# A change to a kernel

A Trainium2 kernel in Tile. Each change is traced through the code before it is run; then its result is given, and at the end why.

## The inputs

From the reference program:

~~~python
D_MODEL = 1024
BATCH = 1
SEQ = 512
DEPTH = 2
MIX_WIDTH = D_MODEL
POOL_WIDTH = MIX_WIDTH // 2
POOL_WINDOWS = (2, 4, 8, 16)
POOL_GROUPS = len(POOL_WINDOWS)
POOL_GC = POOL_WIDTH // POOL_GROUPS
N_HEADS = 4
QK_NOPE = 128
QK_ROPE = 64
V_HEAD = 128
QK_HEAD = QK_NOPE + QK_ROPE
MLA_WIDTH = N_HEADS * V_HEAD
Q_LORA = 384
KV_LORA = 256
ROPE_THETA = 10000.0
SOFTMAX_SCALE = 1.0 / math.sqrt(QK_HEAD)
Q_BLOCK = 128
IN_COLS = POOL_WIDTH + Q_LORA + KV_LORA + QK_ROPE
D_FF = 2816
N_SUBLAYERS = 3
EPS = 1e-6
DEPTH_2 = 1
CTX_LEN = 256
GRID_W = 64
MIX_WIDTH_2 = 2 * D_MODEL
SSD_DINNER = MIX_WIDTH_2 // 2
SSD_HEADDIM = 64
SSD_HEADS = SSD_DINNER // SSD_HEADDIM
SSD_GROUPS = 2
SSD_STATE = 64
SSD_CHUNK = 128
SSD_CONV_CH = SSD_DINNER + 2 * SSD_GROUPS * SSD_STATE
GDN_WIDTH = MIX_WIDTH_2 - SSD_DINNER
GDN_HEADDIM = 128
GDN_HEADS = GDN_WIDTH // GDN_HEADDIM
GDN_CHUNK = 64
GDN_CONV_CH = 3 * GDN_WIDTH
CONV_K = 5
N_DIR = 2
D_FF_2 = 4 * D_MODEL
IN_DIM = sum(IN_SIZES)
def setup_inputs(seed=0):
    out = dict(first_inputs(seed))
    for name, value in second_inputs(seed + 1).items():
        if name != "x":
            out[name + "_2"] = value
    return out
def setup_inputs(seed=0):
    import zlib
    import numpy as np
    out = dict(_drawn_inputs(seed))
    spreads = {}
    factors = {'q_a_norm': 8.0, 'kv_a_norm': 4.805, 'ssd_D_2': 25.635}
    for name, (base, spread) in spreads.items():
        noise = np.random.default_rng([zlib.crc32(name.encode()), seed]).standard_normal(out[name].shape)
        drawn = base * np.exp(spread * noise) if base else spread * noise
        out[name] = __import__('jax').numpy.asarray(drawn.astype(out[name].dtype))
    for name, factor in factors.items():
        out[name] = (out[name] * factor).astype(out[name].dtype)
    return out
~~~

## The kernel

This version passes the check below. Parts that the changes do not touch are left out, as marked.

~~~python
import math
from collections import deque
import numpy as np
import concourse.bass as bass
from concourse import mybir
F32 = mybir.dt.float32
F32R = mybir.dt.float32r
I32 = mybir.dt.int32
AF = mybir.ActivationFunctionType
ALU = mybir.AluOpType
AX = mybir.AxisListType
PSUM = bass.MemoryType.PSUM
P = 128
S = 512
D = 1024
DT = D // P
DEPTH = 2
F = 2816
QL, KVL, ROPE, NOPE, VH, NH = 384, 256, 64, 128, 128, 4
POOLW = 512
WINDOWS = (2, 4, 8, 16)
SM_SCALE = 1.0 / math.sqrt(NOPE + ROPE)
EPS = 1e-6
NEG = -1.0e30
C_ID, C_ONES, C_CAUS, C_FREQ, C_CNT = 0, 128, 256, 384, 385
C_TRI = C_CNT + 63 + 1
C_N = C_TRI + 2 * P
TC = 256
NCK = 6
CKL = 4
H = S // 2
HALVES = (slice(0, H), slice(H, S))
HD = 64
SW = 1024
XBC0, DT0, QKV0, GATE0, AB0 = 1024, 2304, 2336, 5408, 6432
ROW = 64
def const_table():
# ... lines 38 to 43 left out
    c[:, C_FREQ] = np.tile(inv.astype(np.float32), 4)
# ... lines 45 to 51 left out
class Builder:
    def __init__(self, tc, a):
        self.tc, self.nc, self.a = tc, tc.nc, a
        self.bg = deque()
        self.raw_w = 256
        self.psb = {}
        self.uid = 0
    def nm(self, s):
        self.uid += 1
        return f"{s}_{self.uid}"
    def tick(self, n=1):
        for _ in range(n):
            if self.bg:
                self.bg.popleft()()
    def drain(self):
        while self.bg:
            self.bg.popleft()()
    def t(self, pool, shape, tag, dt=F32, bufs=None):
        if bufs is None:
            return pool.tile(list(shape), dt, tag=tag, name=self.nm(tag))
        return pool.tile(list(shape), dt, tag=tag, name=self.nm(tag), bufs=bufs)
    def tmp(self, shape=(P, S), dt=F32, tag="tmp", bufs=None):
        return self.t(self.ptmp, shape, tag, dt, bufs)
    def ps(self, tag="mm"):
        pool = self.pmm if tag == "mm" else self.ptr if tag == "ptr" else self.pps
        return self.t(pool, (P, S), tag, bufs=self.psb.get(tag, 2))
    def load(self, nk, pieces, width=256):
        raw = self.t(self.praw, (P, 8, self.raw_w), "raw")
        c = 0
        for ap in pieces:
            n = ap.shape[-1]
            self.nc.sync.dma_start(out=raw[:, :nk, c:c + n], in_=ap)
            c += n
        return raw
    def w_tile(self):
        t = self.t(self.pw, (P, 2, 8, P), "w", F32R)
        return t[:, 0], t[:, 1]
    def split_w(self, raw, nk, c0, n=P):
        hi, lo = self.w_tile()
        src = raw[:, :nk, c0:c0 + n]
        self.nc.scalar.copy(out=hi[:, :nk, :n], in_=src)
        self.nc.vector.tensor_tensor(out=lo[:, :nk, :n], in0=src, in1=hi[:, :nk, :n].bitcast(F32), op=ALU.subtract)
        return hi, lo
    def mm3(self, out, ahi, alo, bhi, blo, start, stop):
        mm = self.nc.tensor.matmul
        mm(out=out, lhsT=ahi, rhs=bhi, start=start, stop=False)
        mm(out=out, lhsT=ahi, rhs=blo, start=False, stop=False)
        mm(out=out, lhsT=alo, rhs=bhi, start=False, stop=stop)
    def split(self, src, hi, lo):
        self.nc.scalar.copy(out=hi, in_=src)
        self.nc.vector.tensor_tensor(out=lo, in0=src, in1=hi.bitcast(F32), op=ALU.subtract)
    def sumsq(self, src, acc, first, scale=1.0):
        nc = self.nc
        if first:
            nc.scalar.activation(out=acc, in_=src, func=AF.Square, scale=scale)
        else:
            sq = self.tmp()[:, :src.shape[-1]]
            nc.scalar.activation(out=sq, in_=src, func=AF.Square, scale=scale)
            nc.vector.tensor_add(out=acc, in0=acc, in1=sq)
    def mean_cols(self, acc, tag):
        m = acc.shape[-1] // P
        ps = self.ps(tag)
        for i in range(m):
            self.nc.tensor.matmul(out=ps[:, i:i + 1], lhsT=acc[:, i * P:(i + 1) * P], rhs=self.one1, start=True, stop=True)
        return ps[:, :m]
    def small(self, m):
        return self.t(self.psm, (P, 8), "ms", bufs=4)[:, :m]
    def bcast_cols(self, r, tag):
        m = r.shape[-1]
        ps = self.ps(tag)
        for i in range(m):
            self.nc.tensor.matmul(out=ps[:, i * P:(i + 1) * P], lhsT=r[:, i:i + 1].to_broadcast((P, P)), rhs=self.ident, start=True, stop=True)
        return ps[:, :m * P]
    def rstd(self, acc, n, tag="nrm"):
        ps = self.mean_cols(acc, tag)
        m = self.small(ps.shape[-1])
        self.nc.vector.tensor_scalar(out=m, in0=ps, scalar1=1.0 / n, scalar2=EPS, op0=ALU.mult, op1=ALU.add)
        return self.bcast_cols(self.rsqrt(m), tag)
    def rstd2(self, acc, acc_g, n):
        nc = self.nc
        p1, p2 = self.mean_cols(acc, "nrm"), self.mean_cols(acc_g, "mod")
        k = p1.shape[-1]
        m = self.small(2 * k)
        nc.vector.tensor_scalar(out=m[:, :k], in0=p1, scalar1=1.0 / n, scalar2=EPS, op0=ALU.mult, op1=ALU.add)
        nc.vector.tensor_scalar(out=m[:, k:], in0=p2, scalar1=1.0 / n, scalar2=None, op0=ALU.mult)
        nc.vector.scalar_tensor_tensor(out=m[:, k:], in0=m[:, :k], scalar=EPS, in1=m[:, k:], op0=ALU.mult, op1=ALU.add)
        r = self.rsqrt(m)
        return r[:, :k], r[:, k:]
# ... lines 140 to 167 left out
    def new_acc(self):
        return self.t(self.pacc, (P, S), "acc")
# ... lines 170 to 178 left out
        ps = self.ps("mod")
# ... lines 180 to 200 left out
    def layer_par(self, l):
        a = self.a
        names = [("ada_b", 72), ("ffn1_norm", 8), ("mix_norm", 8), ("ffn2_norm", 8), ("q_a_norm", 3), ("kv_a_norm", 2), ("pool_scale", 4)]
        cols = self.transposed_rows([a[n][l].rearrange("(t p) -> t p", p=P) for n, _ in names], f"par{l}", self.p1)
        d, o = {}, 0
        for n, k in names:
            d[n] = cols[:, o:o + k]
            o += k
        return d
    def setup_late(self):
        self.par.append(self.layer_par(1))
        self.fin_norm = self.transposed_rows([self.a["final_norm"].rearrange("(t p) -> t p", p=P)], "fin_norm", self.p1)
        self.rope_tables()
        self.setup2()
    def load_x(self):
        nc, a = self.nc, self.a
        self.x = [self.t(self.px, (P, S), f"x{t}") for t in range(DT)]
        xr = a["x"][0].rearrange("(n p) d -> p n d", p=P)
        for h in range(2):
            raw = self.t(self.praw, (P, 8, 256), "raw").rearrange("p a b -> p (a b)").rearrange("p (n d) -> p n d", n=4)
            nc.sync.dma_start(out=raw, in_=xr[:, :, h * 512:(h + 1) * 512])
            for j in range(4):
                ps = self.ps()
                for n in range(4):
                    nc.tensor.transpose(ps[:, n * P:(n + 1) * P], raw[:, n, j * P:(j + 1) * P], self.ident)
                nc.scalar.copy(out=self.x[h * 4 + j], in_=ps)
    def mod_first(self, w, vec, j, out, bias):
        nc = self.nc
        raw = self.t(self.pw, (P, 2, 8, P), "w").rearrange("p a k n -> p (a k n)").rearrange("p (k n) -> p k n", k=8)
# ... lines 230 to 235 left out
        ps = self.ps("pg" if j % 2 else "pu")
# ... lines 237 to 243 left out
        nc.vector.tensor_add(out=out[:, 2 * j:2 * j + 2], in0=ps[:, :2], in1=bias[:, 2 * j:2 * j + 2])
    def mod_chunk(self, w, vec, j, out, bias, extra=None):
        nc = self.nc
        jobs = ([extra] if extra else []) + [(vec, out)]
# ... lines 248 to 264 left out
    def gscale(self, g, sc, name, pool=None):
        out = self.t(pool or self.pc, (P, 8), name)
        self.nc.vector.scalar_tensor_tensor(out=out, in0=sc, scalar=1.0, in1=g, op0=ALU.add, op1=ALU.mult)
        return out
    def half(self, g, name):
        out = self.t(self.p1, (P, 8), name)
        self.nc.vector.tensor_scalar(out=out, in0=g, scalar1=0.5, scalar2=None, op0=ALU.mult)
        return out
    def mods(self, l):
        w, par = self.a["ada_w"][l], self.par[l]
        m = self.t(self.p1, (P, 72), f"mod{l}")
        d = {}
        def sl(i):
            return m[:, 8 * i:8 * i + 8]
        def fin(i):
            r, k = divmod(i, 3)
            if k == 0:
                d[f"sh{r}"] = sl(i)
            elif k == 1:
                d[f"gs{r}"] = self.gscale(par[("ffn1_norm", "mix_norm", "ffn2_norm")[r]], sl(i), f"gs{l}{r}", self.p1)
            else:
                d[f"g{r}"] = sl(i) if r == 1 else self.half(sl(i), f"hg{l}{r}")
        for j in range(36):
            def work(j=j):
                (self.mod_first if l == 0 and j < 8 else self.mod_chunk)(w, self.c_act, j, m, par["ada_b"])
                if j % 4 == 3:
                    fin(j // 4)
            self.bg.append(work)
        return d
    def gemm(self, items, act, halves):
        xh, xl = act
        for c in (HALVES if halves else (slice(0, S),)):
            for ps, wh, wl, nk in items:
                for k in range(nk):
                    self.mm3(ps[:, c], wh[:, k, :], wl[:, k, :], xh[:, k, c], xl[:, k, c], k == 0, k == nk - 1)
# ... lines 300 to 337 left out
    def ffn(self, wg, wu, wd, hm, g, gain=None):
# ... lines 339 to 342 left out
        with self.tc.tile_pool(name=self.nm("ffn"), bufs=2, reuse_waits="tile") as pool:
# ... lines 344 to 384 left out
    def rope(self, ps, out):
        nc = self.nc
        tmp = self.tmp()
        for q in range(4):
            o = q ^ 1
            nc.vector.tensor_mul(out=tmp[q * 32:(q + 1) * 32, :], in0=ps[o * 32:(o + 1) * 32, :], in1=self.sin[q * 32:(q + 1) * 32, :])
        nc.vector.tensor_mul(out=out, in0=ps, in1=self.cos)
        nc.vector.tensor_add(out=out, in0=out, in1=tmp)
    def mixer1(self, l, hm, g):
# ... lines 394 to 398 left out
        DH = NOPE + ROPE
        acc_out = self.new_acc()
        o1, o2, o3 = POOLW, POOLW + QL, POOLW + QL + KVL
        with self.tc.tile_pool(name=self.nm("mix"), bufs=1, reuse_waits="tile") as pool:
            nbuf = dict(f=5, c=10, q=10, u=1, win=3, kr=1)
            def row(tag, dt=F32, w=S):
                return self.t(pool, (P, 16 + S if tag in ("u", "win") else S), tag, dt, bufs=nbuf[tag])[:, :w]
            def proj(specs, halves):
                items = []
                for ps, raw, c0 in specs:
                    items.append((ps, *self.split_w(raw, 8, c0), 8))
                self.gemm(items, hm, halves)
# ... lines 411 to 421 left out
            def lora_norm(f, gcol):
                acc, out = self.tmp(), []
                for j, f_ in enumerate(f):
                    self.sumsq(f_, acc, j == 0)
                r = self.rstd(acc, len(f) * P)
                for j, f_ in enumerate(f):
                    hi, lo = row("c", F32R), row("c", F32R)
                    nc.vector.scalar_tensor_tensor(out=f_, in0=f_, scalar=gcol[:, j:j + 1], in1=r, op0=ALU.mult, op1=ALU.mult)
                    self.split(f_, hi, lo)
                    out.append((hi, lo))
                return out
# ... lines 433 to 456 left out
            def feat(act, raw, c0):
                nk = len(act)
                wh, wl = self.split_w(raw, nk, c0)
                ps = self.ps("pg")
                for k in range(nk):
                    self.mm3(ps, wh[:, k, :], wl[:, k, :], act[k][0], act[k][1], k == 0, k == nk - 1)
                return ps
            qn, kn, qr, v = [], [], [], []
            def queries(hp):
                rq = self.load(3, [wq[:, :, (2 * hp + i) * DH:(2 * hp + i) * DH + NOPE] for i in range(2)])
                rr = self.load(3, [wq[:, :, (2 * hp + i) * DH + NOPE:(2 * hp + i + 1) * DH] for i in range(2)])
                rk = self.load(2, [wkv[:, :, (2 * hp + i) * 256:(2 * hp + i) * 256 + NOPE] for i in range(2)])
                for i in range(2):
                    qn.append(row("q"))
                    nc.scalar.copy(out=qn[-1], in_=feat(cq, rq, i * P))
                    kn.append(row("q"))
                    nc.scalar.copy(out=kn[-1], in_=feat(ckv, rk, i * P))
                qr.append(row("q"))
                self.rope(feat(cq, rr, 0), qr[-1])
# ... lines 476 to 558 left out
        def rows(ap):
            return ap.rearrange("(t p) -> t p", p=P)
# ... lines 561 to 597 left out
            def work(j=j):
                self.mod_chunk(w, self.c2[:, 0:8], j, m, p2["b_mod_2"], (self.c2[:, 8:16], mc) if j < 8 else None)
                if j == 7:
                    d["sh1"], d["sh1c"] = m[:, 0:8], mc[:, 0:8]
                    d["gs1"] = self.gscale(p2["norm1_g_2"], m[:, 8:16], "gs2_1")
                    d["gs1c"] = self.gscale(p2["norm1_g_2"], mc[:, 8:16], "gs2_1c")
                    for n in range(TC // P):
                        self.bg.insert(3 * n + 1, lambda n=n: self.ctx_rows(n, d))
                if j == 23:
                    d["g1"], d["sh2"], d["g2"] = m[:, 16:24], m[:, 24:32], m[:, 40:48]
                    d["gs2"] = self.gscale(p2["norm2_g_2"], m[:, 32:40], "gs2_2")
# ... lines 609 to 623 left out
    def big(self, tag):
        return self.t(self.pm if tag in ("cvP", "E") else self.pF, (P, NCK * P), tag, bufs=2 if tag in ("cvP", "E1", "R1") else 1)
    def silu_half(self, u, tag):
        nc = self.nc
        t = self.big(tag)[:, :u.shape[-1]]
        nc.scalar.activation(out=t, in_=u, func=AF.Tanh)
        nc.vector.scalar_tensor_tensor(out=u, in0=t, scalar=1.0, in1=u, op0=ALU.add, op1=ALU.mult)
# ... lines 631 to 634 left out
        ss = self.small(3)
# ... lines 636 to 650 left out
    def load_ctx(self):
        hi, lo = [self.t(self.phc, (P, DT, TC), tag, F32R) for tag in ("ch", "cl")]
        for t0, m in ((0, 3), (3, 3), (6, 2)):
            h = self.big("E1" if t0 else "cvS")[:, :m * TC].rearrange("p (t s) -> p t s", t=m)
            self.nc.sync.dma_start(out=h, in_=self.hc_d[:, t0:t0 + m, :])
            self.split(h, hi[:, t0:t0 + m, :], lo[:, t0:t0 + m, :])
        return hi, lo
    def proj2(self, raw, c0, act, n):
        wh, wl = raw if isinstance(raw, tuple) else self.split_w(raw, 8, c0)
        ps = self.ps()
        for k in range(8):
            self.mm3(ps[:, :n], wh[:, k, :], wl[:, k, :], act[0][:, k, :], act[1][:, k, :], k == 0, k == 7)
        return ps
    def proj_silu(self, raw, hm, t):
        nc = self.nc
        ps = self.proj2(raw, 0, hm, S)
        nc.scalar.activation(out=t, in_=ps, func=AF.Tanh, scale=0.5)
        nc.vector.scalar_tensor_tensor(out=t, in0=t, scalar=1.0, in1=ps, op0=ALU.add, op1=ALU.mult)
        return t
    def conv_silu(self, w, raw, c0, hm, hc, tag, etag):
        nc = self.nc
        taps, bias = w
# ... lines 673 to 676 left out
        for act, ln, off in ((hm, S, 0), (hc, TC, S)):
# ... lines 678 to 682 left out
            pv = pad.rearrange("p (r c) -> p r c", r=rows)
            nc.scalar.copy(out=pv[:, :, 2:2 + wid], in_=ps[:, :ln].rearrange("p (r c) -> p r c", r=rows))
            o = u[:, off:off + ln]
            if bias is None:
                nc.scalar.activation(out=o, in_=ps[:, :ln], func=AF.Copy, scale=taps[2])
            else:
                nc.scalar.activation(out=o, in_=ps[:, :ln], func=AF.Identity, scale=taps[2], bias=bias)
            ov = o.rearrange("p (r c) -> p r c", r=rows)
            for k in (0, 1, 3, 4):
# ... lines 692 to 694 left out
    def tok_major(self, src, nck, tag="ptr"):
        out = []
        for c0 in range(0, nck, 4):
            m = min(4, nck - c0)
            ps = self.ps(tag)
            for i in range(m):
                self.nc.tensor.transpose(ps[:, i * P:(i + 1) * P], src[:, (c0 + i) * P:(c0 + i + 1) * P], self.ident)
            out.append((ps[:, :m * P].rearrange("p (n f) -> p n f", f=P), c0, m))
        return out
    def bc(self, cols):
        return cols.unsqueeze(2).to_broadcast((P, cols.shape[1], P))
    def gates(self, hm, hc):
# ... lines 707 to 710 left out
        for o, c, n in ((0, 0, 16), (16, 32, 8), (24, 48, 8)):
            for d in range(2):
                src = raw[:, :, c + d * n:c + (d + 1) * n]
                sl = slice(d * 32 + o, d * 32 + o + n)
                nc.scalar.copy(out=wh[:, :, sl], in_=src)
                nc.vector.tensor_tensor(out=wl[:, :, sl], in0=src, in1=wh[:, :, sl].bitcast(F32), op=ALU.subtract)
        gr = self.big("cvP")
        for act, off, n in ((hc, S, TC), (hm, 0, S)):
            ps = self.ps()
            for k in range(8):
                self.mm3(ps[:64, :n], wh[:, k, :64], wl[:, k, :64], act[0][:, k, :], act[1][:, k, :], k == 0, k == 7)
            nc.scalar.copy(out=gr[:64, off:off + n], in_=ps[:64, :n])
        ps = self.ps("pst")
        for n in range(NCK):
            nc.tensor.transpose(ps[:, n * 64:(n + 1) * 64], gr[:64, n * P:(n + 1) * P], self.ident[:64, :64])
        N = NCK * 64
        def sm(tag, pool=self.pgt):
            return self.t(pool, (P, NCK, 64), tag)
        def tm():
            return self.t(self.pB, (P, S), "Sd", bufs=4)[:, :N].rearrange("p (n c) -> p n c", c=64)
        def tm2():
            return self.t(self.pV, (P, CKL, 2, HD), "xd", bufs=2).rearrange("p n h d -> p (n h d)")[:, :N].rearrange("p (n c) -> p n c", c=64)
        def full(t_):
            return t_.rearrange("p n c -> p (n c)")
        def rowb(t_):
            return t_.unsqueeze(1).to_broadcast((P, NCK, 64))
        x, t1, t2, t3 = tm(), tm(), tm(), tm()
        nc.vector.tensor_add(out=x, in0=ps[:, :N].rearrange("p (n c) -> p n c", c=64), in1=rowb(self.dtb))
        beta = sm("beta")
        nc.scalar.activation(out=full(beta), in_=full(x), func=AF.Tanh, scale=0.5)
        nc.vector.tensor_scalar(out=full(beta), in0=full(beta), scalar1=1.0, scalar2=0.5, op0=ALU.add, op1=ALU.mult)
        V = nc.vector
        V.scalar_tensor_tensor(out=full(t1), in0=full(x), scalar=-1.0, in1=full(x), op0=ALU.mult, op1=ALU.max)
        nc.scalar.activation(out=full(t1), in_=full(t1), func=AF.Exp, scale=-1.0)
        V.tensor_scalar(out=full(t2), in0=full(t1), scalar1=2.0, scalar2=None, op0=ALU.add)
        V.reciprocal(out=full(t2), in_=full(t2))
        V.tensor_mul(out=full(t1), in0=full(t1), in1=full(t2))
        V.tensor_mul(out=full(t2), in0=full(t1), in1=full(t1))
        V.tensor_scalar(out=full(t3), in0=full(t2), scalar1=1.0 / 17.0, scalar2=None, op0=ALU.mult)
        for k in range(7, 0, -1):
            V.scalar_tensor_tensor(out=full(t3), in0=full(t3), scalar=1.0 / (2 * k + 1), in1=full(t2), op0=ALU.add, op1=ALU.mult)
        V.scalar_tensor_tensor(out=full(t3), in0=full(t3), scalar=1.0, in1=full(t1), op0=ALU.add, op1=ALU.mult)
        V.tensor_scalar(out=full(x), in0=full(x), scalar1=0.0, scalar2=None, op0=ALU.max)
        dt = sm("dt", self.pB)
        V.scalar_tensor_tensor(out=full(dt), in0=full(t3), scalar=2.0, in1=full(x), op0=ALU.mult, op1=ALU.add)
        ag = tm2()
        V.tensor_mul(out=ag, in0=dt, in1=rowb(self.nega))
        cum, tot = sm("cum"), tm2()
        for d in range(2):
            pc = self.ps("py")
            nc.tensor.matmul(out=pc[:, :N], lhsT=self.tri[d], rhs=full(ag), start=True, stop=True)
            nc.vector.tensor_copy(out=cum[:, :, d * 32:(d + 1) * 32], in_=pc[:, :N].rearrange("p (n c) -> p n c", c=64)[:, :, d * 32:(d + 1) * 32])
        pc = self.ps("py")
        nc.tensor.matmul(out=pc[:, :N], lhsT=self.ones, rhs=full(ag), start=True, stop=True)
        nc.vector.tensor_copy(out=full(tot), in_=pc[:, :N])
        ecum, edec, etot, wdec, nec = sm("ecum", self.pB), sm("edec"), sm("etot"), sm("wdec", self.pB), sm("nec")
        nc.scalar.activation(out=full(ecum), in_=full(cum), func=AF.Exp)
        V.tensor_sub(out=full(edec), in0=full(tot), in1=full(cum))
        nc.scalar.activation(out=full(edec), in_=full(edec), func=AF.Exp)
        nc.scalar.activation(out=full(etot), in_=full(tot), func=AF.Exp)
        V.tensor_mul(out=full(wdec), in0=full(dt), in1=full(edec))
        V.tensor_scalar(out=full(nec), in0=full(ecum), scalar1=-1.0, scalar2=None, op0=ALU.mult)
        rows = self.big("E1")[:64, :]
        for c0, m in ((0, 4), (4, 2)):
            pr = self.ps("ptr")
            for i in range(m):
                nc.tensor.transpose(pr[:64, i * P:(i + 1) * P], cum[:, c0 + i, :], self.ident)
            nc.vector.tensor_copy(out=rows[:, c0 * P:(c0 + m) * P], in_=pr[:64, :m * P])
        self.ncum = sm("ncum", self.pB)
        V.tensor_scalar(out=full(self.ncum), in0=full(cum), scalar1=-1.0, scalar2=None, op0=ALU.mult)
        self.rows_d = self.t(self.pd, (64, NCK * P), "rows_d")
        nc.sync.dma_start(out=self.rows_d, in_=rows)
        self.cum, self.ecum, self.edec, self.etot, self.wdec, self.nec, self.dt, self.beta = cum, ecum, edec, etot, wdec, nec, dt, beta
    def row_bcast(self, r, n, tag="R"):
        t = self.t(self.pm, (P, S), tag, bufs=2) if tag == "R" else self.big(tag)[:, :n]
        self.nc.sync.dma_start(out=t, in_=self.rows_d[r:r + 1, :n].to_broadcast((P, n)))
        return t
    def decay(self, R, col, nck, sign, e):
        nc = self.nc
        for n in range(nck):
            sl = slice(n * P, (n + 1) * P)
            c = self.cum[:, n, col:col + 1]
            if sign < 0:
                c = self.ncum[:, n, col:col + 1]
            nc.scalar.activation(out=e[:, sl], in_=R[:, sl], func=AF.Relu, scale=-float(sign), bias=c)
        nc.scalar.activation(out=e, in_=e, func=AF.Exp, scale=-1.0)
        return e
    def ssd_taps(self, i):
        return [self.cws[:, k * 10 + i:k * 10 + i + 1] for k in range(5)], self.cbs[:, i:i + 1]
    def ssd_begin(self, hm):
        w_in = self.a["w_in_2"][0].rearrange("(k p) n -> p k n", p=P)
        CT = self.conv_silu(self.ssd_taps(9), self.load(8, [w_in[:, :, XBC0 + SW + P:XBC0 + SW + 2 * P]]), 0, hm, None, "cvP", "E")
        self.CTs = self.t(self.pB, (P, S), "CTs")
        self.nc.vector.tensor_copy(out=self.CTs, in_=CT[:, :S])
        self.zs = {i: self.ssd_gate(i, hm) for i in range(2)}
    def ssd_gate(self, ft, hm):
        w_in = self.a["w_in_2"][0].rearrange("(k p) n -> p k n", p=P)
        raw = self.load(8, [w_in[:, :, ft * P:(ft + 1) * P]])
        return self.proj_silu(raw, hm, self.t(self.pV, (P, S), "Ez", bufs=2))
    def ssd_start(self, hm, hc):
        nc, a = self.nc, self.a
        w_in = a["w_in_2"][0].rearrange("(k p) n -> p k n", p=P)
        BT = self.conv_silu(self.ssd_taps(8), self.load(8, [w_in[:, :, XBC0 + SW:XBC0 + SW + P]]), 0, hm, hc, "cvS", "E")
        btok = self.t(self.pB, (P, NCK, P), "btok")
        for ps, c0, m in self.tok_major(BT, NCK):
            nc.scalar.copy(out=btok[:, c0:c0 + m, :], in_=ps)
        self.BTs = self.t(self.pB, (P, S), "BTs")
        nc.vector.tensor_copy(out=self.BTs, in_=BT[:, :S])
        self.btok = btok
    def ssd_grams(self, g):
        nc = self.nc
        gs_ = slice(g * 64, g * 64 + 64)
        ps = self.ps("py")
        for n in range(CKL):
            sl = slice(n * P, (n + 1) * P)
            nc.tensor.matmul(out=ps[:, sl], lhsT=self.BTs[gs_, sl], rhs=self.CTs[gs_, sl], start=True, stop=True)
        self.Gm = []
        for d in range(2):
            self.Gm.append(self.t(self.pB, (P, S), f"gm{d}"))
            nc.vector.tensor_mul(out=self.Gm[d].rearrange("p (n f) -> p n f", f=P), in0=ps.rearrange("p (n f) -> p n f", f=P),
                                 in1=self.tri[d].unsqueeze(1).to_broadcast((P, CKL, P)))
    def ssd_tile(self, ft, hm, hc):
        nc, a = self.nc, self.a
        w_in = a["w_in_2"][0].rearrange("(k p) n -> p k n", p=P)
        g = ft // 4
        if ft % 4 == 0:
            self.ssd_grams(g)
        btok, Gm, CTs = self.btok, self.Gm, self.CTs
        gs_ = slice(g * 64, g * 64 + 64)
        raw = self.load(8, [w_in[:, :, XBC0 + ft * P:XBC0 + (ft + 1) * P]])
        xT = self.conv_silu(self.ssd_taps(ft), raw, 0, hm, hc, "cvS", "E")
        xt = self.t(self.pV, (P, NCK, 2, HD), "xt", bufs=2)
        for ps, c0, m in self.tok_major(xT, NCK):
            nc.scalar.copy(out=xt[:, c0:c0 + m].rearrange("p n h d -> p n (h d)"), in_=ps)
        zs = self.zs.pop(ft, None) or self.ssd_gate(ft, hm)
        def hb(t_, d, nck):
            c = d * 32 + 2 * ft
            return t_[:, :nck, c:c + 2].unsqueeze(3).to_broadcast((P, nck, 2, HD))
        Hs, Sd, xds = [], [], []
        for d in range(2):
            xd = self.t(self.pV, (P, CKL, 2, HD), "xd", bufs=2)
            nc.gpsimd.tensor_mul(out=xd, in0=xt[:, :CKL], in1=hb(self.dt, d, CKL))
            xds.append(xd)
            xw = self.t(self.pB, (P, NCK, 2, HD), "xw", bufs=2)
            nc.gpsimd.tensor_mul(out=xw, in0=xt, in1=hb(self.wdec, d, NCK))
            H = self.t(self.pB, (P, 5, P), "H", bufs=2)
            order = [4, 5, 0, 1, 2, 3] if d == 0 else [5, 4, 3, 2, 1, 0]
            for s_, n in enumerate(order[:-1]):
                if s_ % 4 == 0:
                    bank = self.ps("pch")
                    for i, n_ in enumerate(order[s_:min(s_ + 4, 5)]):
                        nc.tensor.matmul(out=bank[gs_, i * P:(i + 1) * P], lhsT=btok[:, n_, gs_], rhs=xw[:, n_].rearrange("p h d -> p (h d)"), start=True, stop=True)
                st = bank[:, s_ % 4 * P:(s_ % 4 + 1) * P]
                if s_ == 0:
                    nc.vector.tensor_copy(out=H[gs_, 0, :], in_=st[gs_, :])
                else:
                    for h in range(2):
                        c = d * 32 + 2 * ft + h
                        hs = slice(h * HD, (h + 1) * HD)
                        nc.vector.scalar_tensor_tensor(out=H[gs_, s_, hs], in0=H[gs_, s_ - 1, hs], scalar=self.etot[gs_, n, c:c + 1], in1=st[gs_, hs], op0=ALU.mult, op1=ALU.add)
            Hs.append((H, {n: i + 1 for i, n in enumerate(order[2:])}))
            hd_ = []
            for h in range(2):
                c = d * 32 + 2 * ft + h
                sd = self.t(self.pB, (P, S), "Sd", bufs=4)
                self.decay(self.row_bcast(c, S), c, CKL, 1, sd)
                nc.gpsimd.tensor_mul(out=sd, in0=sd, in1=Gm[d])
                hd_.append(sd)
            Sd.append(hd_)
        yp = self.ps("py")
        for n in range(CKL):
            sl = slice(n * P, (n + 1) * P)
            for h in range(2):
                o = yp[:, n * P + h * HD:n * P + (h + 1) * HD]
                for d in range(2):
                    nc.tensor.matmul(out=o, lhsT=Sd[d][h][:, sl], rhs=xds[d][:, n, h, :], start=d == 0, stop=d == 1)
        y = self.t(self.pV, (P, CKL, 2, HD), "v1")
        for h in range(2):
            c = 2 * ft + h
            nc.vector.scalar_tensor_tensor(out=y[:, :, h, :], in0=xt[:, :CKL, h, :], scalar=self.Drow[:, c:c + 1], in1=yp.rearrange("p (n h d) -> p n h d", n=CKL, h=2)[:, :, h, :], op0=ALU.mult, op1=ALU.add)
        for d in range(2):
            H, idx = Hs[d]
            ip = self.ps("py")
            for n in range(CKL):
                nc.tensor.matmul(out=ip[:, n * P:(n + 1) * P], lhsT=CTs[gs_, n * P:(n + 1) * P], rhs=H[gs_, idx[n], :], start=True, stop=True)
            t_ = self.t(self.pV, (P, CKL, 2, HD), "v2")
            nc.vector.tensor_mul(out=t_, in0=ip.rearrange("p (n h d) -> p n h d", n=CKL, h=2), in1=hb(self.ecum, d, CKL))
            (nc.vector if ft == 7 else nc.gpsimd).tensor_add(out=y, in0=y, in1=t_)
        yT = self.ps("py")
        yf = y.rearrange("p n h d -> p (n h d)")
        for n in range(CKL):
            nc.tensor.transpose(yT[:, n * P:(n + 1) * P], yf[:, n * P:(n + 1) * P], self.ident)
        v = self.t(self.pV, (P, S), "v0")
        nc.vector.scalar_tensor_tensor(out=v, in0=yT, scalar=0.5, in1=zs, op0=ALU.mult, op1=ALU.mult)
        nc.sync.dma_start(out=self.v_d[ft], in_=v)
        if ft % 4 == 0:
            self.ssd_ss = self.t(self.pV, (P, S), "v3")
        ss = self.ssd_ss
        if ft % 4 == 0:
            nc.scalar.activation(out=ss, in_=v, func=AF.Square)
        else:
            sq = self.t(self.pV, (P, CKL, 2, HD), "v2").rearrange("p n h d -> p (n h d)")
            nc.scalar.activation(out=sq, in_=v, func=AF.Square)
            nc.gpsimd.tensor_add(out=ss, in0=ss, in1=sq)
        if ft % 4 == 3:
            r = self.rstd(ss, SW // 2, "py")
            nc.scalar.copy(out=ss, in_=r)
            nc.sync.dma_start(out=self.ss_d[g], in_=ss)
    def store_y(self, v, t, gcol, gate):
        nc = self.nc
        ps = self.ps("pop")
        for n in range(CKL):
            nc.tensor.transpose(ps[:, n * P:(n + 1) * P], v[:, n * P:(n + 1) * P], self.ident)
        yt = self.tmp(bufs=1)
        nc.vector.scalar_tensor_tensor(out=yt, in0=ps, scalar=gcol, in1=gate, op0=ALU.mult, op1=ALU.mult)
        nc.sync.dma_start(out=self.y_d[t], in_=yt)
    def gdn_taps(self, i):
        return [self.cwg[:, k * 24 + i:k * 24 + i + 1] for k in range(5)], None
    def gdn_keys(self, h, hm, hc):
# ... lines 930 to 932 left out
        kc = self.conv_silu(self.gdn_taps(8 + h), raw, 0, hm, hc, "cvP", "E1")
        kt = self.t(self.pF, (P, NCK, P), "ktok")
        self.l2(kc, NCK, kt, 1.0, "pst", "tmpV")
        nc.sync.dma_start(out=self.kt_d[h], in_=kt)
        kT = self.t(self.pF, (P, NCK * P), "kT")
        for ps, c0, m in self.tok_major(kt.rearrange("p n f -> p (n f)"), NCK, "pst"):
            nc.scalar.copy(out=kT[:, c0 * P:(c0 + m) * P], in_=ps.rearrange("p n f -> p (n f)"))
        nc.sync.dma_start(out=self.kT_d[h], in_=kT)
        grams = []
        for c0, m in ((0, 4), (4, 2)):
            ps = self.ps("pst")
            for i in range(m):
                sl = slice((c0 + i) * P, (c0 + i + 1) * P)
                nc.tensor.matmul(out=ps[:, i * P:(i + 1) * P], lhsT=kT[:, sl], rhs=kT[:, sl], start=True, stop=True)
            grams.append(ps)
        blk_d = self.t(self.pd, (2, NCK, 4, 32, 32), "blk_d", bufs=8)
        for d in range(2):
            c = d * 32 + 16 + h
            e = self.decay(self.row_bcast(c, NCK * P, "R1"), c, NCK, -1, self.big("E1"))
            sg = 1 if d == 0 else -1
            nc.gpsimd.affine_select(out=e, in_=e, pattern=[[0, NCK], [-sg, P]], compare_op=ALU.is_gt, fill=0.0, base=0, channel_multiplier=sg)
            A = self.t(self.pF, (P, NCK, P), "A")
            ev = e.rearrange("p (n f) -> p n f", f=P)
            nc.gpsimd.tensor_mul(out=ev, in0=ev, in1=self.bc(self.beta[:, :, c + 8]))
            for ps, c0, m in ((grams[0], 0, 4), (grams[1], 4, 2)):
                nc.vector.tensor_mul(out=A[:, c0:c0 + m, :], in0=ev[:, c0:c0 + m, :], in1=ps[:, :m * P].rearrange("p (n f) -> p n f", f=P))
            nc.sync.dma_start(out=self.A_d[h, d], in_=A)
            ad = self.t(self.pF, (P, NCK, 32), "ad", bufs=2)
            for b in range(4):
                bs = slice(b * 32, (b + 1) * 32)
                nc.scalar.copy(out=ad[bs], in_=A[bs, :, bs])
            if d:
                at = self.t(self.pF, (P, NCK, 32), "ad", bufs=2)
                nc.vector.transpose(out=at.rearrange("p u c -> p (u c)"), in_=ad.rearrange("p u c -> p (u c)"))
                ad = at
            nc.sync.dma_start(out=blk_d[d].rearrange("u b r c -> (b r) u c"), in_=ad)
        return blk_d
    def gdn_solve(self, h, blks):
        nc = self.nc
        nb = NCK * 4
        G = nc.gpsimd
        L = self.t(self.pm, (P, 32, 32), "L")
        Y = self.t(self.pm, (P, 32, 32), "Y")
        G.memset(L, 0.0)
        for i in range(2):
            for d in range(2):
                o = i * 64 + d * 32
                nc.sync.dma_start(out=L[o:o + nb], in_=blks[i][d].rearrange("u b r c -> (u b) r c"))
        G.memset(Y, 0.0)
        G.memset(Y.rearrange("p r c -> p (r c)")[:, 0:1024:33], 1.0)
        t_ = self.t(self.pm, (P, 256), "st_tmp")
        for j in range(31):
            r_, c_ = 31 - j, j + 1
            tv = t_[:, :r_ * c_].rearrange("p (r c) -> p r c", c=c_)
            G.tensor_mul(out=tv, in0=L[:, j + 1:32, j:j + 1].to_broadcast((P, r_, c_)), in1=Y[:, j:j + 1, 0:c_].to_broadcast((P, r_, c_)))
            G.tensor_sub(out=Y[:, j + 1:32, 0:c_], in0=Y[:, j + 1:32, 0:c_], in1=tv)
        for i in range(2):
            for d in range(2):
                o = i * 64 + d * 32
                nc.sync.dma_start(out=self.inv_d[h + i, d].rearrange("u b r c -> (u b) r c"), in_=Y[o:o + nb])
    def gdn_values(self, h, hm, hc):
        nc, a = self.nc, self.a
# ... lines 995 to 998 left out
        for ps, c0, m in self.tok_major(vc, NCK):
            nc.scalar.copy(out=vt[:, c0:c0 + m, :], in_=ps)
        raw = self.load(8, [w_in[:, :, QKV0 + h * P:QKV0 + (h + 1) * P]])
        qc = self.conv_silu(self.gdn_taps(h), raw, 0, hm, None, "cvP", "E")
        qt = self.tmp(tag="tmpV")
        self.l2(qc[:, :S], CKL, qt.rearrange("p (n f) -> p n f", f=P), float(P), "ptr", "tmpV")
        qT = self.t(self.pV, (P, S), "xd", bufs=2)
        for ps, c0, m in self.tok_major(qt, CKL):
            nc.scalar.copy(out=qT, in_=ps.rearrange("p n f -> p (n f)"))
        raw = self.load(8, [w_in[:, :, GATE0 + h * P:GATE0 + (h + 1) * P]])
        g = self.proj_silu(raw, hm, self.t(self.pV, (P, S), "Ez", bufs=2))
        return vt, qT, g
    def l2(self, src, nck, out, scale, tag, ttag):
        nc = self.nc
        banks = self.tok_major(src, nck, tag)
        ss = self.t(self.psm, (P, 8), "l2s", bufs=2)[:, :nck]
        for ps, c0, m in banks:
            sq = self.tmp(tag=ttag)[:, :m * P]
            nc.scalar.activation(out=sq, in_=ps.rearrange("p n f -> p (n f)"), func=AF.Square)
            nc.vector.reduce_sum(out=ss[:, c0:c0 + m], in_=sq.rearrange("p (n f) -> p n f", f=P), axis=AX.X)
        nc.vector.tensor_scalar(out=ss, in0=ss, scalar1=scale, scalar2=EPS * scale, op0=ALU.mult, op1=ALU.add)
        r = self.rsqrt(ss)
        for ps, c0, m in banks:
            for i in range(m):
                nc.scalar.activation(out=out[:, c0 + i, :], in_=ps[:, i, :], func=AF.Copy, scale=r[:, c0 + i:c0 + i + 1])
    def gdn_inverse(self, st):
        nc = self.nc
        A, yc = st["A"], st["yc"]
        N = NCK
        yt = self.t(self.pG, (P, 2 * N, 32), "yt")
        nc.vector.transpose(out=yt.rearrange("p u c -> p (u c)"), in_=yc.rearrange("p u c -> p (u c)"))
        XT = self.t(self.pG, (P, 2 * N, P), "XT", bufs=2)
        nc.gpsimd.memset(XT, 0.0)
        X = (yc, yt)
        Xt = (yt, yc)
        us = [slice(d * N, (d + 1) * N) for d in range(2)]
        bl = [slice(b * 32, (b + 1) * 32) for b in range(4)]
        def cols(ps, w):
            return ps[:, :N * w].rearrange("p (n c) -> p n c", c=w)
        for d in range(2):
            for b in range(4):
                nc.scalar.copy(out=XT[bl[b], us[d], bl[b]], in_=Xt[d][bl[b], us[d], :])
        pairs = [(0, 0, 1), (0, 2, 3), (1, 1, 0), (1, 3, 2)]
        pm = self.ps("pin")
# ... lines 1043 to 1045 left out
        M = self.t(self.pG, (P, N, 32), "M")
        nc.scalar.copy(out=M, in_=cols(pm, 32))
        left = [(0, 0, 1), (1, 3, 2)]
        px = self.ps("pin")
# ... lines 1050 to 1079 left out
    def gdn_start(self, h, vals):
        nc = self.nc
        def get(shape, tag, src):
            t_ = self.t(self.pG, shape, tag, bufs=2)
            nc.sync.dma_start(out=t_, in_=src)
            return t_
# ... lines 1086 to 1088 left out
        A = [self.t(self.pG, (P, NCK, P), "A", bufs=2) for _ in range(2)]
# ... lines 1090 to 1093 left out
        with self.tc.high_priority(offset=HP):
            XT = self.gdn_inverse(dict(A=A, yc=yc))
# ... lines 1096 to 1131 left out
    def gdn_finish(self, st):
# ... lines 1133 to 1139 left out
        for d in range(2):
            c = d * 32 + 16 + h
            R = self.row_bcast(c, S)
# ... lines 1143 to 1159 left out
        sq = self.tmp(bufs=1)
        nc.scalar.activation(out=sq, in_=op, func=AF.Square)
        ss = self.t(self.psm, (P, 8), "os", bufs=2)[:, :CKL]
# ... lines 1163 to 1170 left out
    def mixer2(self, hm, m2):
        with self.tc.tile_pool(name="pF", bufs=1, reuse_waits="tile") as self.pF, \
                self.tc.tile_pool(name="pB", bufs=1, reuse_waits="tile") as self.pB:
# ... lines 1174 to 1184 left out
    def core2(self, hm, hc, g1):
        with self.tc.tile_pool(name="pG", bufs=1, reuse_waits="tile") as self.pG:
# ... lines 1187 to 1201 left out
    def mlp(self, hm, g, acc):
# ... lines 1203 to 1205 left out
        with self.tc.tile_pool(name="mlp", bufs=2, reuse_waits="tile") as pool:
            for i in range(5):
                if i < 4:
                    hh = self.t(pool, (P, 8, S), "hh", F32R)
                    hl = self.t(pool, (P, 8, S), "hl", F32R)
                    for j0 in range(0, 8, 2):
# ... lines 1212 to 1220 left out
                        for j, it in enumerate(items):
                            j += j0 + 2 - len(items)
                            s = self.tmp()
                            nc.scalar.activation(out=s, in_=it[0], func=AF.Relu)
                            nc.vector.tensor_mul(out=s, in0=s, in1=s)
                            self.split(s, hh[:, j, :], hl[:, j, :])
# ... lines 1227 to 1245 left out
    def out_proj2(self, g, acc):
        nc = self.nc
        with self.tc.tile_pool(name="yo", bufs=1, reuse_waits="tile") as pool:
            yh, yl = [self.t(pool, (P, 8, S), f"y{i}", F32R) for i in range(2)]
            for t in range(8):
                yf = self.tmp()
                nc.sync.dma_start(out=yf, in_=self.y_d[8 + t])
                self.split(yf, yh[:, t, :], yl[:, t, :])
            self.down(self.a["w_out_2"][0], 8, 8, (yh, yl), g, [(acc, None)])
    def store_x(self, out, c):
        nc = self.nc
        for n in range(c.start // P, c.stop // P):
            o = self.t(self.praw, (P, 8, 256), "raw").rearrange("p a b -> p (a b)")[:, :D]
            for hf in range(2):
                ps = self.ps()
                for j in range(4):
                    nc.tensor.transpose(ps[:, j * P:(j + 1) * P], self.x[hf * 4 + j][:, n * P:(n + 1) * P], self.ident)
                nc.vector.tensor_copy(out=o[:, hf * 512:(hf + 1) * 512], in_=ps)
            nc.sync.dma_start(out=out[n * P:(n + 1) * P, :], in_=o)
HP = 600
LAG = 4
GORD = ((4, 5, 0, 1, 2, 3), (5, 4, 3, 2, 1, 0))
BUFG = dict(Sh=4, Vn=4)
class LazyCols:
    def __init__(self, d, k):
        self.d, self.k = d, k
    def __getitem__(self, i):
        return self.d[self.k][i]
def body(tc, a, stop=None):
    nc = tc.nc
    b = Builder(tc, a)
    pool = tc.tile_pool
    rw = dict(reuse_waits="tile")
    with pool(name="pc", bufs=1) as b.pc, pool(name="pmm", bufs=2, space=PSUM) as b.pmm, pool(name="pd", bufs=1, space=bass.MemoryType.DRAM) as b.pd:
        for n, shape in (("x_d", (DT, P, S)), ("hc_d", (P, DT, TC)), ("y_d", (16, P, S)), ("v_d", (8, P, S)), ("ss_d", (2, P, S)), ("kt_d", (8, P, NCK, P)), ("kT_d", (8, P, NCK * P)),
                         ("A_d", (8, 2, P, NCK, P)),
                         ("inv_d", (8, 2, NCK, 4, 32, 32))):
            setattr(b, n, b.t(b.pd, shape, n))
        with pool(name="pact", bufs=2) as b.pact:
            with pool(name="prope", bufs=1) as b.prope, pool(name="praw", bufs=3) as b.praw, \
# ... lines 1286 to 1305 left out
            with pool(name="phc", bufs=1, **rw) as b.phc:
                with pool(name="praw2", bufs=3, **rw) as b.praw, pool(name="pw2", bufs=2, **rw) as b.pw, \
# ... lines 1308 to 1313 left out
                    for t in b.padl + b.padc[:1]:
                        nc.gpsimd.memset(t, 0.0)
                    with pool(name="ptr", bufs=1, space=PSUM, **rw) as b.ptr, pool(name="pV", bufs=1, **rw) as b.pV:
                        with pool(name="pps2", bufs=2, space=PSUM, **rw) as b.pps:
# ... lines 1318 to 1338 left out
_INS = (
# ... lines 1340 to 1345 left out
def kernel(**inputs):
# ... lines 1347 to 1351 left out
    for name in _INS:
        v = np.ascontiguousarray(inputs[name])
        arrays[f"in_{name}"] = v
        aps[name] = nc.dram_tensor(f"in_{name}", v.shape, mybir.dt.from_np(v.dtype), kind="ExternalInput").ap()
    v = const_table()
    arrays["in_const"] = v
    aps["const"] = nc.dram_tensor("in_const", v.shape, F32, kind="ExternalInput").ap()
    aps["out"] = nc.dram_tensor("out", (1, S, D), F32, kind="ExternalOutput").ap()[0]
# ... lines 1360 to 1364 left out
~~~

## The check

Each version is built for the chip and then run in the instruction-level simulator with its race detector on. The run must end, and the outputs must be finite and agree with the reference within bounds. A version can fail by a data race, a semaphore race, a deadlock, NaN or inf, wrong values, a read of memory that it has not written, or a refusal by the build. The simulator fills memory that was never written with NaN and refuses most reads of bytes that still belong to an earlier tile. Tile gives a tile its slot at its first write; tiles of one tag take their slots in the order in which the code first writes them, while other ready work may be reordered; a deadlock over slots is found when the kernel is built.

## Change 1, to the kernel above

~~~diff
--- before.py
+++ after.py
@@ -755,7 +755,7 @@
         V.scalar_tensor_tensor(out=full(dt), in0=full(t3), scalar=2.0, in1=full(x), op0=ALU.mult, op1=ALU.add)
         ag = tm2()
         V.tensor_mul(out=ag, in0=dt, in1=rowb(self.nega))
-        cum, tot = sm("cum"), tm2()
+        cum, tot = sm("cum", self.pB), tm2()
         for d in range(2):
             pc = self.ps("py")
             nc.tensor.matmul(out=pc[:, :N], lhsT=self.tri[d], rhs=full(ag), start=True, stop=True)
@@ -776,7 +776,7 @@
             for i in range(m):
                 nc.tensor.transpose(pr[:64, i * P:(i + 1) * P], cum[:, c0 + i, :], self.ident)
             nc.vector.tensor_copy(out=rows[:, c0 * P:(c0 + m) * P], in_=pr[:64, :m * P])
-        self.ncum = sm("ncum", self.pB)
+        self.ncum = sm("ncum")
         V.tensor_scalar(out=full(self.ncum), in0=full(cum), scalar1=-1.0, scalar2=None, op0=ALU.mult)
         self.rows_d = self.t(self.pd, (64, NCK * P), "rows_d")
         nc.sync.dma_start(out=self.rows_d, in_=rows)
@@ -786,14 +786,10 @@
         self.nc.sync.dma_start(out=t, in_=self.rows_d[r:r + 1, :n].to_broadcast((P, n)))
         return t
     def decay(self, R, col, nck, sign, e):
-        nc = self.nc
         for n in range(nck):
             sl = slice(n * P, (n + 1) * P)
-            c = self.cum[:, n, col:col + 1]
-            if sign < 0:
-                c = self.ncum[:, n, col:col + 1]
-            nc.scalar.activation(out=e[:, sl], in_=R[:, sl], func=AF.Relu, scale=-float(sign), bias=c)
-        nc.scalar.activation(out=e, in_=e, func=AF.Exp, scale=-1.0)
+            c = (self.ncum if sign > 0 else self.cum)[:, n, col:col + 1]
+            self.nc.scalar.activation(out=e[:, sl], in_=R[:, sl], func=AF.Exp, scale=float(sign), bias=c)
         return e
     def ssd_taps(self, i):
         return [self.cws[:, k * 10 + i:k * 10 + i + 1] for k in range(5)], self.cbs[:, i:i + 1]
@@ -874,7 +870,7 @@
                 c = d * 32 + 2 * ft + h
                 sd = self.t(self.pB, (P, S), "Sd", bufs=4)
                 self.decay(self.row_bcast(c, S), c, CKL, 1, sd)
-                nc.gpsimd.tensor_mul(out=sd, in0=sd, in1=Gm[d])
+                nc.vector.scalar_tensor_tensor(out=sd, in0=sd, scalar=BIG, in1=Gm[d], op0=ALU.min, op1=ALU.mult)
                 hd_.append(sd)
             Sd.append(hd_)
         yp = self.ps("py")
@@ -895,7 +891,7 @@
                 nc.tensor.matmul(out=ip[:, n * P:(n + 1) * P], lhsT=CTs[gs_, n * P:(n + 1) * P], rhs=H[gs_, idx[n], :], start=True, stop=True)
             t_ = self.t(self.pV, (P, CKL, 2, HD), "v2")
             nc.vector.tensor_mul(out=t_, in0=ip.rearrange("p (n h d) -> p n h d", n=CKL, h=2), in1=hb(self.ecum, d, CKL))
-            (nc.vector if ft == 7 else nc.gpsimd).tensor_add(out=y, in0=y, in1=t_)
+            nc.gpsimd.tensor_add(out=y, in0=y, in1=t_)
         yT = self.ps("py")
         yf = y.rearrange("p n h d -> p (n h d)")
         for n in range(CKL):
@@ -911,7 +907,7 @@
         else:
             sq = self.t(self.pV, (P, CKL, 2, HD), "v2").rearrange("p n h d -> p (n h d)")
             nc.scalar.activation(out=sq, in_=v, func=AF.Square)
-            nc.gpsimd.tensor_add(out=ss, in0=ss, in1=sq)
+            nc.vector.tensor_add(out=ss, in0=ss, in1=sq)
         if ft % 4 == 3:
             r = self.rstd(ss, SW // 2, "py")
             nc.scalar.copy(out=ss, in_=r)
@@ -953,9 +949,9 @@
             nc.gpsimd.affine_select(out=e, in_=e, pattern=[[0, NCK], [-sg, P]], compare_op=ALU.is_gt, fill=0.0, base=0, channel_multiplier=sg)
             A = self.t(self.pF, (P, NCK, P), "A")
             ev = e.rearrange("p (n f) -> p n f", f=P)
-            nc.gpsimd.tensor_mul(out=ev, in0=ev, in1=self.bc(self.beta[:, :, c + 8]))
-            for ps, c0, m in ((grams[0], 0, 4), (grams[1], 4, 2)):
-                nc.vector.tensor_mul(out=A[:, c0:c0 + m, :], in0=ev[:, c0:c0 + m, :], in1=ps[:, :m * P].rearrange("p (n f) -> p n f", f=P))
+            for n in range(NCK):
+                ps = grams[n // 4][:, n % 4 * P:(n % 4 + 1) * P]
+                nc.vector.scalar_tensor_tensor(out=A[:, n, :], in0=ps, scalar=self.beta[:, n, c + 8:c + 9], in1=ev[:, n, :], op0=ALU.mult, op1=ALU.mult)
             nc.sync.dma_start(out=self.A_d[h, d], in_=A)
             ad = self.t(self.pF, (P, NCK, 32), "ad", bufs=2)
             for b in range(4):
@@ -1263,6 +1259,7 @@
                 nc.vector.tensor_copy(out=o[:, hf * 512:(hf + 1) * 512], in_=ps)
             nc.sync.dma_start(out=out[n * P:(n + 1) * P, :], in_=o)
 HP = 600
+BIG = 3.0e38
 LAG = 4
 GORD = ((4, 5, 0, 1, 2, 3), (5, 4, 3, 2, 1, 0))
 BUFG = dict(Sh=4, Vn=4)
~~~

### Trace

1. Hunks in order.
 - `gates`: `cum` moves from the default pool `pgt` to `pB`, and `ncum` moves from `pB` to `pgt`. Shapes stay (P, 6, 64) F32.
 - `decay`: two activations (Relu, then Exp with scale -1) become one Exp per chunk, and the choice of bias is swapped.
 - `ssd_tile`: the masking multiply on `sd` goes from GpSimd to a Vector min-then-mult with `BIG`; the add on `y` is always on GpSimd; the add on `ss` goes to Vector.
 - `gdn_keys`: one GpSimd multiply and two Vector multiplies per direction become six Vector instructions that read the banks in `grams`.
 - Module level: `BIG = 3.0e38`.

2. Space and slots of the pool swap. Each tile is 6*64*4 = 1536 bytes per partition. `pB` loses one and gains one, and so does `pgt`. Tags `cum` and `ncum` each have one tile and one buffer, so no slot is waited for. Only the order of first writes within the pools shifts. No space total grows.

3. Lifetime of the swapped tiles. `pB` is opened in `mixer2`, and `core2` opens `pG` separately. Does anything read `self.cum` after `pB` ends? The printed readers of the attribute are in `decay` only.
 - `gdn_keys` calls it with sign -1, and that call now reads `self.cum` in `pB`. `gdn_keys` takes tiles from `pF`, which is opened in the same `with` as `pB`, so `pB` is open there.
 - `ssd_tile` passes sign 1 and now reads `ncum` in `pgt`. It takes tiles from `pB` itself.
 - `gdn_finish` fetches `R = self.row_bcast(c, S)`, and its decay call is left out. In the old code a sign of 1 there read `cum` in `pgt`; the new code reads `ncum` in `pgt`. A sign of 1 therefore keeps the pool that it had.
 The swap of pools and the swap of bias agree with each other.

4. Writers before first reads. `cum` is written per direction in columns 0 to 31 and 32 to 63 from `pc`, over all six chunks, which covers all 64 columns. `V.tensor_scalar(out=full(self.ncum), in0=full(cum), scalar1=-1.0 ...)` writes all of `ncum`. The later `self.cum, ... = cum, ...` sets the attribute. The readers `edec`, `ecum` and the transposes into `rows` use the local `cum` and find the same data. Both names exist before any `decay`.

5. Values of `decay`, sign 1. The old form is Relu(-R + cum), then exp of its negative, that is exp(min(0, R - cum)). The new form is exp(1*R + ncum) = exp(R - cum). The two agree wherever R - cum <= 0.
 For sign -1 the old form is Relu(R + ncum), then Exp(-that), that is exp(min(0, cum - R)). The new form is exp(-R + cum). They agree where cum - R <= 0. The bias signs are right in both branches.
 For `nck` = 4, chunks n = 0, 1, 2 and 3 write `e[:, 0:128]`, `[128:256]`, `[256:384]` and `[384:512]`, so all of `sd` is covered. For 6 chunks the last is `[640:768]`, the whole of `big("E1")`.

6. Entries where the exponent is positive. A cumulative sum of non-positive terms `dt * nega` over 128 tokens can fall below -88, so exp may give inf on the side that is masked away. Can inf reach a product with zero?
 In `ssd_tile`, `Gm[d]` is the gram times `tri[d]`, which is zero on the anticausal side. Bare inf times 0 would be NaN. The new line has `scalar=BIG, in1=Gm[d], op0=ALU.min, op1=ALU.mult`: min(inf, 3e38) = 3e38, which is finite in fp32, and 3e38 * 0 = 0. Unmasked entries are at most about 1 and pass through the min unchanged. The product stays finite before the matmul reads `sd`.

7. The mask orientation for that argument. `tri[d]` is the same matrix that forms `cum` as the `lhsT` of a matmul: out[i] = sum over k of tri[k, i] * ag[k]. So tri[k, i] is one exactly where k contributes to i. In `sd`, the partition is the source k and the free index is i, with exponent cum_i - cum_k. For k contributing to i this is a sum of further non-positive terms, hence <= 0. Large exponents fall only where tri is zero, for both directions.

8. `gdn_keys`, sign -1. The exponent is cum_p - cum_f. Then `affine_select` with pattern step -sg and multiplier sg keeps sg*(p - f) > 0 and fills 0.0 elsewhere.
 For d = 0 it keeps p > f, where cum_p <= cum_f. For d = 1 it keeps p < f, and the reverse cumulative sum gives the same sign. The overflowed side is replaced by the fill, not multiplied, before `ev` reaches any product. No inf survives into `A`.

9. New loop in `gdn_keys`. n = 0 takes `grams[0][:, 0:128]`; n = 3 takes `grams[0][:, 384:512]`; n = 4 takes `grams[1][:, 0:128]`; n = 5 takes `grams[1][:, 128:256]`. The second bank was written for m = 2, columns 0 to 255, so no unwritten column is read.
 The scalar `self.beta[:, n, c + 8:c + 9]` is [P, 1] F32 in SBUF. With c = d*32 + 16 + h it indexes d*32 + 24 + h, the same column as the old `c + 8`. The result is (gram * beta) * ev, the old product regrouped.

10. Legality of these operands. The PSUM page of the Trainium skill allows a VectorE instruction at most one tensor input from PSUM; here `in0` is PSUM while `in1` and `out` are SBUF. All tiles start at partition 0, so the start quadrants match. In `ssd_tile` the new instruction has `sd` and `Gm[d]`, both SBUF F32 at partition 0, with an immediate scalar. In-place output over `in0` is elementwise with the same pattern.

11. Moved adds. `nc.gpsimd.tensor_add(out=y, in0=y, in1=t_)` has SBUF tiles only, so GpSimd's lack of PSUM access does not matter at ft = 7. For ft % 4 = 1, 2, 3, `nc.vector.tensor_add` on `ss` and `sq` reads a Square written by ScalarE. The tiles are tracked, and Tile generates the waits across engines. The reader of `y` is the PE transpose, after both adds by dependency.
 Tags `v2`, `v3`, `Sd` and `xd` keep their counts and their order of first writes, so no new slot cycle appears.

12. `gdn_finish` on the unclamped side. Lines 1143 to 1159 are left out, so the mask applied after its `decay` is not visible. A select would drop an inf there; a multiply by a zero mask would make NaN. The printed lines do not settle which, and no verdict can rest on them.

13. Activation legality and inf as an intermediate. The Exp takes an immediate scale of 1.0 or -1.0 and a [P, 1] bias from SBUF. The activation page gives exp a finite path and special results, with +inf as a possible value. The printed consumers clamp or select at once. `BIG` is bound at module level before any call.

14. Weighing. No printed line yields a race, an unwritten read, a space refusal or a wrong value. The riskiest new access is the unclamped exponential in `decay`: `op0=ALU.min` with `BIG` closes it in `ssd_tile`, and `affine_select` closes it in `gdn_keys`. What remains is an inf or NaN through the unseen part of `gdn_finish`. The forecast is a pass, with NaN or inf as the main alternative.

Verdict before the run: it passes the check (chance of passing: 73 in 100).

### Result

The version produced NaN or inf.

~~~text
NonfiniteError: dt.float32@R_2413_17242_set:[[512, 128], [1, 128]]_acted has 6978 nonfinite elements, 42.59033203125%
~~~

## Trying a fix

The message names 6978 nonfinite values in a tile tagged `R`, row pitch 512, 128 columns, with the suffix `acted`. That is 42.59% of 128 * 128, the size of one activation in the new `decay`. `R` comes from `row_bcast`; the suffix likely marks the activation's result. Step 6 saw that exp(R - cum) can overflow on the anticausal side, but trusted the later min with `BIG`. Step 8 likewise trusted `affine_select`. The check refuses the inf when Exp produces it, before either runs. The fused Exp dropped the old Relu clamp. A repair can bound the exponent at zero before Exp, which covers `ssd_tile`, `gdn_keys` and likely the left-out call in `gdn_finish`. Using `ncum` for both signs avoids a late read of `cum` in `pB`.

~~~diff
--- before.py
+++ after.py
@@ -789,6 +789,7 @@
         for n in range(nck):
             sl = slice(n * P, (n + 1) * P)
-            c = (self.ncum if sign > 0 else self.cum)[:, n, col:col + 1]
-            self.nc.scalar.activation(out=e[:, sl], in_=R[:, sl], func=AF.Exp, scale=float(sign), bias=c)
+            c = self.ncum[:, n, col:col + 1]
+            self.nc.vector.tensor_scalar(out=e[:, sl], in0=R[:, sl], scalar1=c, scalar2=0.0, op0=ALU.add, op1=ALU.min if sign > 0 else ALU.max)
+        self.nc.scalar.activation(out=e, in_=e, func=AF.Exp, scale=float(sign))
         return e
     def ssd_taps(self, i):
~~~

Vector forms min(R - cum, 0) for sign 1 and max(R - cum, 0) for sign -1. Exp then scales by the sign, so its exponent is never positive and the result lies in [0, 1], equal to the old value. No tile or space is added, and in-place use is elementwise. Risks are the mixed pointer and immediate scalars, the extra Vector work in the schedule, and a fault in the left-out lines that the early stop hid. A pass is likely. Chance of passing: 86 in 100.

The patched version passed the check.

The run confirms that `decay` with its exponent bounded before Exp passes; it does not show which call failed first, and the patched version was not run on a chip. The message narrows it: the tag `R` with a row pitch of 512 rules out `gdn_keys`, whose tile has the tag `R1` and 768 columns, and leaves `ssd_tile` or the left-out part of `gdn_finish`. The patch cures the overflow for both signs and gives up forming the exponent inside the Exp activation: a Vector instruction per chunk now forms and bounds it. Min with `BIG` now changes nothing and could go. The "late read of `cum` in `pB`" is a guess: the placing of `core2` and the sign in `gdn_finish` are left out.

## Why change 1 failed

The rule comes from the check's list of failures, "NaN or inf", as the run applied it: a non-finite activation result on the way fails the run, even if a later instruction would clamp or replace it. Before the change, Relu kept the operand of Exp at zero or above and the scale of -1.0 made the exponent zero or below, so each result was at most 1 on the masked side too.

On a chip, the min would likely make inf finite before the zero of `Gm[d]` (not run). The consumer in `gdn_finish` is not printed, so harm there is unclear.

The trace in hindsight. Step 6 reached the very place: it says "exp may give inf on the side that is masked away" and then asks only whether inf meets zero. Its close, "The product stays finite before the matmul reads `sd`", covers the product and not the activation's own output. Step 13 repeats this with "The printed consumers clamp or select at once". The unchecked assumption was that an intermediate inf is allowed.

Step 8 has the same gap for sign -1. Steps 12 and 14 placed the remaining risk in `gdn_finish`, while the printed calls in `ssd_tile` and `gdn_keys` already carried it. Step 14 is wrong that the min "closes it in `ssd_tile`" and that `affine_select` closes it in `gdn_keys`: both act after the Exp has written its result.

A look at what the removed Relu did would have shown it: it was the only bound on the exponent, and the patched version passes with that bound back in another form. Steps 5 and 7, which fix the sign and side, hold.

To carry over. When a change removes a clamp before an Exp and bounds the result afterwards, check the Exp's own output on the masked side: this check refuses inf on the way, whatever the next instruction does.
